# A change to a kernel

A Trainium2 kernel in Tile for eight cores. Each change is traced through the code before it is run; then its result is given, and at the end why.

## The inputs

From the reference program:

~~~python
D_MODEL = 1024
BATCH = 1
SEQ = 1024
DEPTH = 2
GRID_W = 64
CTX_LEN = 256
N_MIXERS = 4
MIX_CONV = 0
MIX_POOL = 1
MIX_MLA = 2
MIX_CHUNK = 3
BRANCH = D_MODEL
EPS = 1e-6
CONV_WIDTH = 31
POOL_WINDOWS = (2, 4, 8, 16)
POOL_GROUP = BRANCH // len(POOL_WINDOWS)
MLA_HEADS = D_MODEL // 128
MLA_NOPE = 128
MLA_ROPE = 64
MLA_V = 128
MLA_Q_RANK = 3 * D_MODEL // 8
MLA_KV_RANK = D_MODEL // 4
MLA_KVC = MLA_KV_RANK + MLA_ROPE
MLA_SCALE = (MLA_NOPE + MLA_ROPE) ** -0.5
ROPE_THETA = 10000.0
Q_BLOCK = 128
CHUNK = 128
CHUNK_GROUPS = 8
CHUNK_GC = BRANCH // CHUNK_GROUPS
kernel_name = 'hybrid_interleaved_diffusion_block'
_drawn_inputs = setup_float32
def setup_float32(seed: int = 0) -> dict:
    key = jax.random.key(0)
    ks = iter(jax.random.split(key, 40))
    def nrm(shape, s):
        return jax.random.normal(next(ks), shape, jnp.float32) * s
    nA, nB, nC, nD = (_n_layers_of(k) for k in range(N_MIXERS))
    D, E = D_MODEL, BRANCH
    HQK = MLA_HEADS * (MLA_NOPE + MLA_ROPE)
    HKV = MLA_HEADS * (MLA_NOPE + MLA_V)
    HV = MLA_HEADS * MLA_V
    return {
        'x': nrm((BATCH, SEQ, D), 1.0),
        'c': nrm((BATCH, D), 1.0),
        'ctx': nrm((BATCH, CTX_LEN, D), 1.0),
        'c_ctx': nrm((D,), 1.0),
        'norm_g': 1.0 + nrm((DEPTH, D), 0.05),
        'w_mod': nrm((DEPTH, D, 3 * D), 0.5 * D ** -0.5),
        'b_mod': nrm((DEPTH, 3 * D), 0.01),
        'cv_w_in': nrm((nA, D, 3 * E), D ** -0.5),
        'cv_dw': nrm((nA, CONV_WIDTH, E), CONV_WIDTH ** -0.5),
        'cv_db': nrm((nA, E), 0.01),
        'cv_ln_g': 1.0 + nrm((nA, E), 0.05),
        'cv_ln_b': nrm((nA, E), 0.01),
        'cv_w_out': nrm((nA, E, D), E ** -0.5),
        'pl_w_in': nrm((nB, D, 2 * E), D ** -0.5),
        'pl_w_grp': nrm((nB, len(POOL_WINDOWS), POOL_GROUP, POOL_GROUP), POOL_GROUP ** -0.5),
        'pl_scale': 1.0 + nrm((nB, E), 0.05),
        'pl_w_out': nrm((nB, E, D), E ** -0.5),
        'ml_w_in': nrm((nC, D, MLA_KVC + MLA_Q_RANK + HV), D ** -0.5),
        'ml_q_norm': 1.0 + nrm((nC, MLA_Q_RANK), 0.05),
        'ml_kv_norm': 1.0 + nrm((nC, MLA_KV_RANK), 0.05),
        'ml_w_uq': nrm((nC, MLA_Q_RANK, HQK), MLA_Q_RANK ** -0.5),
        'ml_w_ukv': nrm((nC, MLA_KV_RANK, HKV), MLA_KV_RANK ** -0.5),
        'ml_nope_norm': 1.0 + nrm((nC, 2, MLA_NOPE), 0.05),
        'ml_rope_norm': 1.0 + nrm((nC, 2, MLA_ROPE), 0.05),
        'ml_w_out': nrm((nC, HV, D), HV ** -0.5),
        'ch_w_in': nrm((nD, D, 3 * E), D ** -0.5),
        'ch_ln_g': 1.0 + nrm((nD, E), 0.05),
        'ch_ln_b': nrm((nD, E), 0.01),
        'ch_w_s': nrm((nD, CHUNK_GROUPS, CHUNK, CHUNK), CHUNK ** -0.5),
        'ch_b_s': 1.0 + nrm((nD, CHUNK, CHUNK_GROUPS), 0.05),
        'ch_w_out': nrm((nD, E, D), E ** -0.5),
    }
def setup_float32(seed=0):
    import zlib
    import numpy as np
    out = dict(_drawn_inputs(seed))
    spreads = {}
    factors = {'norm_g': 3.738,
     'b_mod': 6.801,
     'cv_db': 8.0,
     'cv_ln_g': 8.0,
     'cv_ln_b': 33.185,
     'pl_scale': 6.262}
    for name, (base, spread) in spreads.items():
        noise = np.random.default_rng([zlib.crc32(name.encode()), seed]).standard_normal(out[name].shape)
        drawn = base * np.exp(spread * noise) if base else spread * noise
        out[name] = jnp.asarray(drawn.astype(out[name].dtype))
    for name, factor in factors.items():
        out[name] = (out[name] * factor).astype(out[name].dtype)
    return out
def setup_inputs():
    return {k: jnp.asarray(v).astype(jnp.bfloat16) for k, v in setup_float32(0).items()}
~~~

## The kernel

This version passes the check below.

~~~python
import numpy as np
import ml_dtypes
import concourse.bass as bass
from concourse import mybir
from concourse.libnrt import PhysicalAddress, get_dma_mask_from_physical, logical_to_physical_core_id
BF = mybir.dt.bfloat16
F32 = mybir.dt.float32
ACT = mybir.ActivationFunctionType
ALU = mybir.AluOpType
AX = ("core_a", "core_b", "hbm")
EPS = 1e-6
P = 128
H = 144
def input_shard_spec():
    return {
        "x": (None, AX, None),
        "w_mod": (None, None, AX),
        "b_mod": (None, AX),
        "cv_dw": (None, None, AX),
        "cv_db": (None, AX),
    }
def _consts():
    bf = ml_dtypes.bfloat16
    cm = np.zeros((P, 256), np.float32)
    cm[:, :P] = np.eye(P)
    cm[np.arange(P), P + np.arange(P) % 32] = 1
    L = 1024
    tab = np.zeros((8, P, 544), np.float32)
    for core in range(8):
        t = core * P + np.arange(P)
        for g in range(4):
            h = 1 << g
            tab[core, :, g * P:(g + 1) * P] = 1.0 / (np.minimum(t + h, L) - np.maximum(t - h, 0))
        for w in range(2):
            i = core * P - 8 + 16 * w + np.arange(P)
            tab[core, :, 512 + w] = (i >= 0) & (i < L)
        for i in range(8):
            if core > 0:
                tab[core, (core - 1) * 16 + 8 + i, 514 + i] = 1
            if core < 7:
                tab[core, (core + 1) * 16 + i, 522 + i] = 1
    return cm.astype(bf), tab.reshape(8 * P, 544).astype(bf)
def kernel(tc, ins, outs):
    nc = tc.nc
    out = outs[0]
    cm_np, tab_np = _consts()
    cm_d = nc.inline_tensor(cm_np, name="cmask")
    tab_d = nc.inline_tensor(tab_np, name="ctab")
    G8 = [list(range(8))]
    V, S, T, PL = nc.vector, nc.scalar, nc.tensor, nc.gpsimd
    dma = nc.sync.dma_start
    dma2 = nc.scalar.dma_start
    pools = [tc.tile_pool(name="sb", bufs=1), tc.tile_pool(name="ps", bufs=8, space=bass.MemoryType.PSUM)]
    sb, pp = [p.__enter__() for p in pools]
    def st(shape, dt=BF, name=None, tag=None):
        return sb.tile(shape, dt, name=name, tag=tag or name)
    def ps(dt=F32, name="psb"):
        return pp.tile([P, 512 if dt == F32 else 1024], dt, name=name, tag="ps")
    def after(a, b, sync=False):
        cls = mybir.DependencyClass.Sync if sync else mybir.DependencyClass.NoSync
        tc.add_manual_dep(a.ins, b.ins.name, mybir.DependencyInfo(cls, mybir.DependencyReason.DATA), reason="order")
        return a
    vrc = st([8, P], BF, "vrc")
    vra = st([22, P], BF, "vra")
    cm = st([P, 256], BF, "cm")
    xo = st([P, 1024], BF, "xo")
    wm = [st([P, 8, 384], BF, f"wm{i}") for i in range(2)]
    wmr = [ins["w_mod"][i].rearrange("(k p) n -> p k n", p=P) for i in range(2)]
    dma(out=xo[:], in_=ins["x"][0])
    dma2(out=cm[:], in_=cm_d[:, :])
    dma(out=wm[0][:], in_=wmr[0])
    dma(out=vrc[:], in_=ins["c"][0].rearrange("(k p) -> k p", p=P))
    ident = cm[:, 0:P]
    mask = cm[:, P:P + 32]
    ones = st([P, P], BF, "ones")
    V.memset(ones[:], 1.0)
    onesf = st([P, P], F32, "onesf")
    PL.memset(onesf[:], 1.0)
    nhalf = st([P, 2], F32, "nhalf")
    V.memset(nhalf[:], -0.5)
    warm = st([P, 1], BF, "warm")
    S.activation(warm[:], ones[:, 0:1], ACT.Silu)
    dma(out=vra[0:16, :], in_=ins["norm_g"][:, :].rearrange("a (k p) -> (a k) p", p=P))
    dma(out=vra[16:22, :], in_=ins["b_mod"][:, :].rearrange("a (m p) -> (a m) p", p=P))
    xe = st([16, 1024], BF, "xe")
    pid = nc.sync.partition_id()
    w0 = st([P, 8, 3, P], BF, "w0")
    wi = ins["cv_w_in"][0].rearrange("(k p) n -> p k n", p=P)
    def load_w0(j):
        return dma(out=w0[:, :, j, :], in_=wi[:, :, bass.ds(pid * P + j * 1024, P)])
    load_w0(1)
    dma(out=xe[0:8, :], in_=ins["x"][0, 0:8, :])
    dma(out=xe[8:16, :], in_=ins["x"][0, 120:128, :])
    vrb = st([32, P], BF, "vrb")
    PL.memset(vrb[:], 0.0)
    dwr = st([31, P], BF, "dwr")
    dma(out=dwr[:], in_=ins["cv_dw"][0])
    dma(out=vrb[0:8, :], in_=ins["cv_ln_g"][0].rearrange("(k p) -> k p", p=P))
    dma(out=vrb[8:16, :], in_=ins["cv_ln_b"][0].rearrange("(k p) -> k p", p=P))
    dma(out=vrb[24:25, :], in_=ins["cv_db"][:, :])
    marks = st([P, 16], BF, "marks")
    nmark = [0]
    def mark():
        n = nmark[0]
        nmark[0] += 1
        return after(PL.memset(marks[0:1, n:n + 1], 0.0), cc.last_trigger)
    xg = [st([P, 8, 2, P], BF, f"xg{i}") for i in range(4)]
    modg = [st([P, 8, 3], F32, f"modg{i}") for i in range(2)]
    edg = st([P, 1024], BF, "edg")
    sgr = st([P, 8, H], BF, "sgr")
    yrx = st([P, 8, H + 4], BF, "yrx")
    V.memset(yrx[:], 1.0)
    yr = yrx[:, :, 2:H + 2]
    shared = xg + modg + [edg, sgr, yrx]
    ctx = tc.collective(replica_groups=G8, shared_outs=[t[:] for t in shared], sems=len(shared) + 4)
    cc = ctx.__enter__()
    sem = {id(t): s for t, s in zip(shared, cc.sems)}
    fsem = cc.sems[len(shared):]
    def gather(dst, src, pat):
        inc = cc.remote_dma_broadcast_einops(dst[:], src, remote_sem=sem[id(dst)], repeat=pat)
        cc.wait_inc(sem[id(dst)], inc, acquire=[dst[:]])
        return mark()
    def a2a(dst, src_tile):
        src = src_tile[:]
        src = bass.AP(src.tensor, src.offset, [list(src.ap[0]), [P, 8], [1, H]])
        view = dst[:, :, 2:H + 2] if dst is yrx else dst[:]
        inc = cc.remote_dma_broadcast_einops(view, src, remote_sem=sem[id(dst)],
                                             rearrange="R p S f -> S p R f")
        cc.wait_inc(sem[id(dst)], inc, acquire=[dst[:]])
        return mark()
    def spin(n, src, dep=None, w=512):
        pj = ps(F32, "pj")
        for _ in range(n):
            r = T.matmul(pj[:, 0:w], ident, src, start=True, stop=True)
            if dep is not None:
                after(r, dep)
        return r
    ss2 = st([P, 2], F32, "ss2")
    ssx = st([P, 1], F32, "ssx")
    junk = st([P, 512], BF, "junk")
    junk2 = st([P, 512], BF, "junk2")
    S.activation(junk[:], xo[:, 0:512], ACT.Square, accum_out=ss2[:, 0:1])
    V.scalar_tensor_tensor(junk2[:], xo[:, 512:1024], 1.0, xo[:, 512:1024], ALU.mult, ALU.mult, accum_out=ss2[:, 1:2])
    V.tensor_tensor(ssx[:], ss2[:, 0:1], ss2[:, 1:2], ALU.add)
    rx = st([P, 1], F32, "rx")
    V.tensor_scalar(rx[:], ssx[:], 1.0 / 1024, EPS, ALU.mult, ALU.add)
    PL.tensor_tensor(rx[:], rx[:], nhalf[:, 0:1], ALU.pow)
    xh = st([P, 1024], BF, "xh")
    xs = st([P, 8, P], BF, "xs")
    def send_x(i):
        c = slice(256 * i, 256 * i + 256)
        V.tensor_scalar(xh[:, c], xo[:, c], rx[:], None, ALU.mult)
        tp = ps(BF, "tp")
        for j in range(2):
            T.transpose(tp[:, j * P:(j + 1) * P], xh[:, (2 * i + j) * P:(2 * i + j + 1) * P], ident)
        (S.copy if i == 1 else V.tensor_copy)(xs[:, 2 * i:2 * i + 2, :].rearrange("p k f -> p (k f)"), tp[:, 0:256])
        return gather(xg[i], xs[:, 2 * i:2 * i + 2, :], "R p k f -> S p R k f")
    cp0 = send_x(0)
    tv = ps(BF, "tv")
    T.transpose(tv[:, 0:8], vrc[:, :], ident[0:8, 0:8])
    vecc = st([P, 8], F32, "vecc")
    V.tensor_copy(vecc[:], tv[:, 0:8])
    tva = ps(BF, "tva")
    lasttva = T.transpose(tva[:, 0:22], vra[:, :], ident[0:22, 0:22])
    sc_ = st([P, 8], BF, "silc")
    vec = st([P, 22], F32, "vec")
    V.tensor_copy(vec[:], tva[:, 0:22])
    silc = S.activation(sc_[:], vecc[:], ACT.Silu)
    mods = [st([P, 3], F32, f"mods{i}") for i in range(2)]
    def mod(i, dep=None, vdep=None):
        pm = ps(F32, "pm")
        for m in range(3):
            for k in range(8):
                r = T.matmul(pm[:, m:m + 1], wm[i][:, k, m * P:(m + 1) * P], sc_[:, k:k + 1], start=k == 0, stop=k == 7)
                if m == 0 and k == 7:
                    pm1 = r
                if dep is not None:
                    after(r, dep)
        m = V.tensor_tensor(mods[i][:], pm[:, 0:3], vec[:, 16 + 3 * i:19 + 3 * i], ALU.add)
        if vdep is not None:
            after(m, vdep)
        gather(modg[i], mods[i][:], "R p m -> S p R m")
        return r, pm1
    def mod_vec(i, dep=None):
        A = st([P, 8], F32, f"A{i}")
        mg = modg[i][:].rearrange("p r m -> p (r m)")
        a = V.scalar_tensor_tensor(A[:], mg[:, 8:16], 1.0, vec[:, 8 * i:8 + 8 * i], ALU.add, ALU.mult)
        if dep is not None:
            after(a, dep)
        return A, mg[:, 0:8], mg[:, 16:24]
    pmm, pm1 = mod(0)
    A0, sh0, gt0 = mod_vec(0)
    after(load_w0(0), pmm, True)
    send_x(1)
    send_x(2)
    cp3 = send_x(3)
    gather(edg, xe[:], "R p f -> S (R p) f")
    after(load_w0(2), cp3, True)
    xT = st([P, 8, H], BF, "xT")
    tp = ps(BF, "tp")
    for k in range(8):
        lasttp = T.transpose(tp[:, k * P:(k + 1) * P], xo[:, k * P:(k + 1) * P], ident)
    pdw = ps(F32, "pdw")
    for p in range(4):
        for j in range(4):
            m = T.matmul(pdw[32 * p:32 * p + 32, 8 * j:8 * j + 8], dwr[:, 32 * j:32 * j + 32], ident[0:31, p:32:4],
                         start=True, stop=True, tile_position=(0, 32 * p), skip_group_check=True)
            after(m, lasttp)
    lasttp = spin(1, xo[:, 0:256], m, 256)
    S.copy(xT[:, :, 8:136], tp[:, :].rearrange("p (k f) -> p k f", k=8))
    after(dma(out=wm[1][:], in_=wmr[1]), cp3, True)
    tab = st([P, 544], BF, "tab")
    after(dma(out=tab[:], in_=tab_d[bass.ds(pid * P, P), :]), cp3, True)
    sel = tab[:, 514:530]
    wo0 = st([P, 8, 1024], BF, "wo0")
    wo1 = st([P, 8, 1024], BF, "wo1")
    wpl = st([P, 8, 2048], BF, "wpl")
    wgrp = st([P, 4, 2, 256], BF, "wgrp")
    plr = st([8, P], BF, "plr")
    wo0r = ins["cv_w_out"][0].rearrange("(k p) n -> p k n", p=P)
    wo1r = ins["pl_w_out"][0].rearrange("(k p) n -> p k n", p=P)
    wplr = ins["pl_w_in"][0].rearrange("(k p) n -> p k n", p=P)
    for hh in range(2):
        s4 = slice(4 * hh, 4 * hh + 4)
        after(dma(out=wo0[:, s4, :], in_=wo0r[:, s4, :]), cp3, True)
    after(dma(out=plr[:], in_=ins["pl_scale"][0].rearrange("(k p) -> k p", p=P)), cp3, True)
    after(dma(out=wpl[:, 0:2, 0:1024], in_=wplr[:, 0:2, 0:1024]), cp3, True)
    sh0b = st([P, 8], BF, "sh0b")
    V.tensor_copy(sh0b[:], sh0)
    w0s = st([P, 3, 8, P], BF, "w0s")
    def scale_w0(j, k0=0, k1=8, dep=None):
        for k in range(k0, k1):
            w = V.tensor_scalar(w0s[:, j, k, :], w0[:, k, j, :], A0[:, k:k + 1], None, ALU.mult)
            if j == 2:
                after(w, dep or bacp)
        return w
    bias0 = st([P, 3], F32, "bias0")
    scale_w0(1)
    lasts0 = scale_w0(0)
    onw = st([P, 512], BF, "onw")
    PL.memset(onw[:], 1.0)
    pin = [[ps(F32, "pin") for _ in range(2)] for _ in range(2)]
    def inproj(acc, j, h, i, last=True):
        r = None
        for kk in range(2):
            k = 2 * i + kk
            r = T.matmul(acc[:, :], w0s[:, j, k, :], xg[i][:, 4 * h:4 * h + 4, kk, :], start=k == 0, stop=last and k == 7)
        return r
    def inproj_h(h, i):
        inproj(pin[h][1], 1, h, i)
        r = inproj(pin[h][0], 0, h, i, False)
        if i == 3:
            r = T.matmul(pin[h][0][:, :], dba[:], onw[:], start=False, stop=True)
        return r
    pb0 = ps(F32, "pb0")
    def bias_mm(n, j, dep):
        for k in range(8):
            m = T.matmul(pb0[:, n:n + 1], w0[:, k, j, :], sh0b[:, k:k + 1], start=k == 0, stop=k == 7, skip_group_check=True)
            after(m, dep)
        return m
    for h in range(2):
        r = after(inproj(pin[h][1], 1, h, 0), lasttp)
    tvb = ps(BF, "tvb")
    after(T.transpose(tvb[:, 0:32], vrb[:, :], ident[0:32, 0:32]), r)
    pinb = bias_mm(0, 1, r)
    for h in range(2):
        pin0 = inproj(pin[h][0], 0, h, 0, False)
    pin1 = bias_mm(2, 0, pin0)
    for i in (1, 2):
        for h in range(2):
            inproj_h(h, i)
    V.tensor_scalar(bias0[:, 0:1], pb0[:, 0:1], 0.5, None, ALU.mult)
    V.tensor_copy(bias0[:, 2:3], pb0[:, 2:3])
    dba = st([P, P], BF, "dba")
    bacp = V.tensor_scalar(dba[:], ident, bias0[:, 2:3], None, ALU.mult)
    vecb = st([P, 32], F32, "vecb")
    V.tensor_copy(vecb[:], tvb[:, 0:32])
    lng, lnb, db = vecb[:, 0:8], vecb[:, 8:16], vecb[:, 24:25]
    dwt = st([P, 4, 8], BF, "dwt")
    S.copy(dwt[:].rearrange("p j q -> p (j q)"), pdw[:, 0:32])
    w4 = st([P, 4, 8, 32], BF, "w4")
    for j in range(4):
        after(V.tensor_tensor(w4[:, j], dwt[:, j, :].unsqueeze(2).broadcast_to([P, 8, 32]),
                              mask.unsqueeze(1).broadcast_to([P, 8, 32]), ALU.mult), lasts0)
    scale_w0(2, 0, 4)
    inproj_h(0, 3)
    lastb1 = inproj(pin[1][1], 1, 1, 3)
    YW = 1024 + 32
    y4 = st([P, 4, YW], BF, "y4")
    PL.memset(y4[:, :, 0:16], 0.0)
    PL.memset(y4[:, :, 1024:YW], 0.0)
    th = st([P, 1024], BF, "th")
    ygp = st([P, 4 + 1024 + 8], BF, "ygp")
    PL.memset(ygp[:, 0:4], 0.0)
    PL.memset(ygp[:, 1028:1036], 0.0)
    sgp = st([P, 1024 + 16], BF, "sgp")
    ycp = st([P, 1024 + 16], BF, "ycp")
    for t in (sgp, ycp):
        PL.memset(t[:, 0:8], 0.0)
        PL.memset(t[:, 1032:1040], 0.0)
    def glu(h):
        sl = slice(512 * h, 512 * h + 512)
        a = S.activation(th[:, sl], pin[h][1][:, :], ACT.Tanh, scale=0.5, bias=bias0[:, 0:1])
        d = V.scalar_tensor_tensor(ygp[:, 4 + 512 * h:516 + 512 * h], th[:, sl], 1.0, pin[h][0][:, :], ALU.add, ALU.mult)
        return a, d
    def rep_mm(acc, j, n0, off, n):
        for p in range(4):
            rows = slice(0, P) if n < 512 else slice(32 * j, 32 * j + 32)
            m = T.matmul(acc[32 * p:32 * p + 32, n0:n0 + n], ident[rows, 32 * j:32 * j + 32], ygp[rows, off + p:off + p + n],
                         start=True, stop=True, tile_position=(rows.start, 32 * p), skip_group_check=True)
            after(m, order[0])
        return m
    pgc = {}
    def gmm(h, ks, dep):
        if h not in pgc:
            pgc[h] = ps(F32, "pgc")
        for k in ks:
            m = T.matmul(pgc[h][:, :], w0s[:, 2, k, :], xg[k // 2][:, 4 * h:4 * h + 4, k % 2, :], start=k == 0, stop=k == 7)
            after(m, dep)
        return m
    def gact(h):
        return after(S.activation(sgp[:, 8 + 512 * h:520 + 512 * h], pgc[h][:, :], ACT.Silu, bias=bias0[:, 1:2]), lastcp)
    def evict(h, pys, plan, adep, vdep):
        for j in range(4):
            dst = y4[:, j, 12 + 512 * h:524 + 512 * h]
            if plan[j] == "A":
                adep = after(S.copy(dst, pys[j][:, :]), adep)
            else:
                vdep = after(V.tensor_copy(dst, pys[j][:, :]), vdep)
        return adep, vdep
    order = [gmm(0, range(2), lastb1)]
    _, lastd = glu(0)
    pys = [ps(F32, "py") for _ in range(4)]
    for j in range(4):
        lastrep = rep_mm(pys[j], j, 0, 1, 512)
    for kk in range(2):
        after(T.matmul(pin[1][0][:, :], w0s[:, 0, 6 + kk, :], xg[3][:, 4:8, kk, :], start=False, stop=False), lastrep)
    lastab = after(T.matmul(pin[1][0][:, :], dba[:], onw[:], start=False, stop=True), lastrep)
    bias_mm(1, 2, lastab)
    lasta, d1 = glu(1)
    lastcp, lastd = evict(0, pys, "AAAV", lasta, lastd)
    after(d1, lastd)
    order[0] = gmm(0, range(2, 3), lastab)
    order[0], _ = mod(1, order[0], d1)
    pys = [ps(F32, "py") for _ in range(4)]
    for j in range(4):
        lastrep = rep_mm(pys[j], j, 0, 513, 512)
    lastcp, lastd = evict(1, pys, "VAVA", lastcp, d1)
    order[0] = lastrep
    for c0, cn in ((0, 480), (480, 272), (752, 272)):
        pc = ps(F32, "pc")
        for q in range(8):
            for j in range(4):
                lastc = T.matmul(pc[32 * j:32 * j + 32, 0:cn], w4[:, j, q, :], y4[:, j, c0 + 4 * q:c0 + 4 * q + cn],
                                 start=q == 0, stop=q == 7, tile_position=(0, 32 * j))
                after(lastc, order[0])
        if c0 == 0:
            py = ps(F32, "py")
            order[0] = lastc
            for j in range(4):
                order[0] = rep_mm(py, j, 4 * j, 1025, 4)
            lastd = after(V.tensor_copy(y4[:, :, 1036:1040], py[:, 0:16].rearrange("p (j c) -> p j c", j=4)), lastd)
            lastd = after(V.tensor_copy(bias0[:, 1:2], pb0[:, 1:2]), lastd)
            scale_w0(2, 4, 8, lastd)
        if c0 == 480:
            yev = V.tensor_scalar(ycp[:, 8 + c0:8 + c0 + cn], pc[:, 0:cn], 0.5, db, ALU.mult, ALU.add)
        else:
            S.activation(ycp[:, 8 + c0:8 + c0 + cn], pc[:, 0:cn], ACT.Identity, scale=0.5, bias=db)
    evm = a2a(yrx, ycp)
    gmm(0, range(3, 8), lastc)
    gact(0)
    g1m = gmm(1, range(4), lastc)
    gt1 = modg[1][:].rearrange("p r m -> p (r m)")[:, 16:24]
    dgt = st([P, 8, P], BF, "dgt")
    after(V.tensor_tensor(dgt[:], ident.unsqueeze(1).broadcast_to([P, 8, P]), gt1.unsqueeze(2).broadcast_to([P, 8, P]), ALU.mult), yev)
    gtb = st([P, 1024], BF, "gtb")
    idA, idB = ident, cm[:, 112:128]
    def gram(pq, src, k):
        a, b = src[:, k, 0:P], src[:, k, 16:H]
        T.matmul(pq[:, 0:P], a, a, start=k == 0, stop=k == 7, skip_group_check=True)
        return T.matmul(pq[:, P:H], b, src[:, k, P:H], start=False, stop=k == 7, skip_group_check=True)
    ids = st([P, P], BF, "ids")
    after(V.tensor_scalar(ids[:], ident, 1.0 / 1024, None, ALU.mult), lasts0)
    def diag_of(pq, dst, add):
        V.scalar_tensor_tensor(junk[:, P:H], pq[:, P:H], 1024 * add, ids[:, 112:128], ALU.add, ALU.mult, accum_out=dst[:, 1:2])
        V.scalar_tensor_tensor(junk[:, 0:P], pq[:, 0:P], 1024 * add, ids[:], ALU.add, ALU.mult, accum_out=dst[:, 0:1])
    val = st([P, 2], F32, "val")
    after(V.tensor_copy(val[:], tab[:, 512:514]), yev)
    def spread(col, dt, name, dep=None, vdep=None, adep=None):
        d = st([P, H], dt, name)
        v = V.tensor_scalar(d[:, 0:P], idA, col[:, 0:1], None, ALU.mult)
        if vdep is not None:
            after(v, vdep)
        if adep is None:
            PL.tensor_scalar(d[:, P:H], idB, col[:, 1:2], None, ALU.mult)
        else:
            after(S.activation(d[:, P:H], idB, ACT.Copy, scale=col[:, 1:2]), adep)
        pb = ps(F32, "pb")
        r = T.matmul(pb[:, 0:H], (ones if dt == BF else onesf)[:], d[:], start=True, stop=True)
        if dep is not None:
            after(r, dep)
        return pb[:, 0:H], r
    pgr = ps(F32, "pgr")
    for r in range(8):
        m = T.matmul(pgr[:, 0:P + 1], yrx[:, r, 2:P + 2], yrx[:, r, 1:P + 2], start=r == 0, stop=r == 7, skip_group_check=True)
        after(m, g1m)
        lastgr = T.matmul(pgr[:, P + 1:H + 2], yrx[:, r, 18:H + 2], yrx[:, r, P + 2:H + 3], start=False, stop=r == 7,
                          skip_group_check=True)
    gmm(1, range(4, 8), lastgr)
    g1a = gact(1)
    mu = st([P, 2], F32, "mu")
    m2 = st([P, 2], F32, "m2")
    rs = st([P, 2], F32, "rs")
    V.tensor_scalar(mu[:], pgr[:, 0:H + 2:H + 1], 1.0 / 1024, None, ALU.mult)
    V.scalar_tensor_tensor(m2[:], mu[:], 1.0, mu[:], ALU.mult, ALU.mult)
    diag_of(pgr[:, 1:H + 1], rs, EPS)
    for w in range(2):
        eps = V.tensor_scalar(rs[:, w:w + 1], rs[:, w:w + 1], m2[:, w:w + 1], EPS, ALU.subtract, ALU.max)
    rsp = PL.tensor_tensor(rs[:], rs[:], nhalf[:], ALU.pow)
    evg = a2a(sgr, sgp)
    after(cc.last_trigger, rsp)
    gtcs = []
    pmu, pbm = spread(mu, BF, "dmu", None, eps)
    mub = st([P, H], BF, "mub")
    mubc = V.tensor_copy(mub[:], pmu)
    for h in range(2):
        pgt = ps(F32, "pgt")
        after(T.matmul(pgt[:, :], ones[:], dgt[:, 4 * h:4 * h + 4, :], start=True, stop=True), pbm)
        gtc = S.copy(gtb[:, 512 * h:512 * h + 512], pgt[:, :])
        gtcs.append(gtc)
    spin(2, w0s[:, 0, 0:4, :], pbm)
    u = st([P, 8, H], BF, "u")
    def u_sub(q, E):
        s2 = slice(2 * q, 2 * q + 2)
        return E.tensor_tensor(u[:, s2], yr[:, s2], mub[:].unsqueeze(1).broadcast_to([P, 2, H]), ALU.subtract)
    prs, pbr = spread(rs, BF, "drs", None, mubc, g1a)
    u_sub(0, V)
    u_sub(1, V)
    after(u_sub(2, PL), evg)
    after(u_sub(3, PL), evg)
    for g in gtcs:
        after(g, g1a)
    rsb = st([P, H], BF, "rsb")
    rsc = V.tensor_copy(rsb[:], prs)
    ph = ps(F32, "ph")
    for k in range(8):
        m = T.matmul(ph[:, 16 * k:16 * k + 16], edg[:, k * P:(k + 1) * P], sel, start=True, stop=True)
        after(m, pbr)
    tpl = ps(BF, "tpl")
    after(T.transpose(tpl[:, 0:8], plr[:, :], ident[0:8, 0:8]), m)
    pls = st([P, 8], F32, "pls")
    spin(4, w0s[:, 0, 0:4, :], pbr)
    z = st([P, 8, H], BF, "z")
    po = [ps(F32, "po") for _ in range(3)]
    def reg(banks, d, w):
        return banks[d // 3][:, (d % 3) * w:(d % 3 + 1) * w]
    vchain = [rsc]
    achain = [gtcs[-1]]
    def vc(x):
        vchain[0] = after(x, vchain[0])
        return x
    def ac(x):
        achain[0] = after(x, achain[0])
    def z_mult(q):
        s2 = slice(2 * q, 2 * q + 2)
        if q == 0:
            for k in range(2):
                vc(V.tensor_tensor(u[:, k, :], u[:, k, :], rsb[:], ALU.mult))
        else:
            vc(V.tensor_tensor(u[:, s2], u[:, s2], rsb[:].unsqueeze(1).broadcast_to([P, 2, H]), ALU.mult))
        if q % 2:
            for k in (2 * q, 2 * q + 1):
                vc(V.tensor_scalar(u[:, k, :], u[:, k, :], lng[:, k:k + 1], lnb[:, k:k + 1], ALU.mult, ALU.add))
            ac(S.activation(z[:, s2], u[:, s2], ACT.Silu))
        else:
            for k in (2 * q, 2 * q + 1):
                ac(S.activation(z[:, k, :], u[:, k, :], ACT.Silu, scale=lng[:, k:k + 1], bias=lnb[:, k:k + 1]))
    def z_gate(k0, k1):
        zl = V.tensor_tensor(z[:, k0:k1], z[:, k0:k1], sgr[:, k0:k1], ALU.mult)
        vc(zl)
        kd = [(k, d) for k in range(k0, k1) for d in range(8)]
        if k1 == 8:
            kd = [(k, d) for ds in ((0, 1, 2), (3, 4, 5), (6, 7)) for k in (6, 7) for d in ds]
        for k, d in kd:
            if 1:
                T.matmul(reg(po, d, H), wo0[:, k, d * P:(d + 1) * P], z[:, k, :], start=k == 0 and d % 3 == 0, stop=k == 7,
                         skip_group_check=True)
        return zl
    z_mult(0)
    z_mult(1)
    z_gate(0, 1)
    z_gate(1, 2)
    z_mult(2)
    z_gate(2, 4)
    z_mult(3)
    z_gate(4, 6)
    zl = z_gate(6, 8)
    A1, sh1, _ = mod_vec(1, zl)
    x1a = st([P, 8, H], BF, "x1a")
    x1n = st([P, 8, P + 4], BF, "x1n")
    after(V.tensor_copy(x1n[:, :, P:P + 1], sh1.unsqueeze(2)), zl)
    ph3 = ph[:, 0:P].rearrange("p (k f) -> p k f", k=8)
    after(V.tensor_copy(pls[:], tpl[:, 0:8]), zl)
    after(V.tensor_copy(xT[:, :, 0:8], ph3[:, :, 0:8]), zl)
    after(V.tensor_copy(xT[:, :, 136:144], ph3[:, :, 8:16]), zl)
    for hh, k0, k1, dep in ((0, 2, 4, evm), (0, 4, 5, evm), (0, 5, 8, evg), (1, 0, 4, evg), (1, 4, 8, evg)):
        after(dma(out=wpl[:, k0:k1, 1024 * hh:1024 * hh + 1024], in_=wplr[:, k0:k1, 1024 * hh:1024 * hh + 1024]), dep, True)
    after(dma(out=wgrp[:], in_=ins["pl_w_grp"][0].rearrange("g (c p) n -> p g c n", p=P)), evg, True)
    after(dma(out=wo1[:, 4:8, :], in_=wo1r[:, 4:8, :]), evg, True)
    for hh in range(2):
        c5 = slice(512 * hh, 512 * hh + 512)
        after(dma(out=wo1[:, 0:4, c5], in_=wo1r[:, 0:4, c5]), evg, True)
    x1t = st([P, 8, H], BF, "x1t")
    GW = P + 1
    pv = {g: ps(F32, "pv") for g in (1, 3, 2, 0)}
    pr = ps(F32, "pr")
    def v_mm(g, ks):
        for k in ks:
            for n in range(2):
                c = 2 * g + n
                m = T.matmul(pv[g][:, n * H:(n + 1) * H], wpl[:, k, c * P:(c + 1) * P], x1a[:, k, :],
                             start=k == 0 and n == 0, stop=k == 7, skip_group_check=True)
        return m
    for d in range(8):
        V.scalar_tensor_tensor(x1t[:, d, :], reg(po, d, H), gt0[:, d:d + 1], xT[:, d, :], ALU.mult, ALU.add)
        S.activation(x1a[:, d, :], x1t[:, d, :], ACT.Copy, scale=A1[:, d:d + 1])
        gram(pr, x1t, d)
        if d >= 5:
            for g in (1, 3, 2, 0):
                v_mm(g, (d - 5,))
    for g in (1, 3, 2, 0):
        v_mm(g, (3,))
    x1r = st([P, 1024], BF, "x1r")
    r1 = st([P, 2], F32, "r1")
    diag_of(pr, r1, EPS)
    V.tensor_scalar(r1[:, 1:2], r1[:, 1:2], EPS, None, ALU.max)
    PL.tensor_tensor(r1[:], r1[:], nhalf[:], ALU.pow)
    dr1 = st([P, H], BF, "dr1")
    V.tensor_scalar(dr1[:, 0:P], idA, r1[:, 0:1], val[:, 0:1], ALU.mult, ALU.mult)
    V.tensor_scalar(dr1[:, P:H], idB, r1[:, 1:2], val[:, 1:2], ALU.mult, ALU.mult)
    v_mm(1, range(4, 8))
    lastv = v_mm(3, range(4, 8))
    pb1 = ps(F32, "pb1")
    after(T.matmul(pb1[:, 0:H], ones[:], dr1[:], start=True, stop=True), lastv)
    r1b = st([P, H], BF, "r1b")
    V.tensor_copy(r1b[:], pb1[:, 0:H])
    for g in (2, 0):
        v_mm(g, range(4, 8))
    bias1 = st([P, 8], F32, "bias1")
    sg1 = st([P, 8, P], BF, "sg1")
    vt = st([P, 8, H], BF, "vt")
    vr = st([P, 8, H], BF, "vr")
    s_a = st([P, 8, H], BF, "s_a")
    s_b = st([P, 8, H], BF, "s_b")
    pd = st([P, 8, P], BF, "pd")
    def v_evict(g):
        t2 = slice(2 * g, 2 * g + 2)
        S.copy(vr[:, t2], pv[g][:, 0:2 * H].rearrange("p (n f) -> p n f", n=2))
        V.tensor_tensor(vt[:, t2], vr[:, t2],
                        r1b[:].unsqueeze(1).broadcast_to([P, 2, H]), ALU.mult)
    def pooled(g):
        t2 = slice(2 * g, 2 * g + 2)
        E = PL if g == 1 else V
        cur, lo, hi, sh = vt, 0, H, 1
        nxt = s_a
        for lev in range(g + 1):
            a = 1 if lev == 0 else sh // 2
            b = 0 if lev == 0 else sh // 2
            lo2, hi2 = lo + a, hi - b
            E.tensor_tensor(nxt[:, t2, lo2:hi2], cur[:, t2, lo2 - a:hi2 - a], cur[:, t2, lo2 + b:hi2 + b], ALU.add)
            cur, nxt = nxt, (s_b if nxt is s_a else s_a)
            lo, hi, sh = lo2, hi2, sh * 2
        E.tensor_tensor(nxt[:, t2, 8:136], cur[:, t2, 8:136],
                        tab[:, g * P:(g + 1) * P].unsqueeze(1).broadcast_to([P, 2, P]), ALU.mult)
        E.tensor_tensor(pd[:, t2], nxt[:, t2, 8:136], vt[:, t2, 8:136], ALU.subtract)
    for hh in range(4):
        s2 = slice(2 * hh, 2 * hh + 2)
        V.tensor_tensor(x1n[:, s2, 0:P], x1a[:, s2, 8:136], r1b[:, 8:136].unsqueeze(1).broadcast_to([P, 2, P]), ALU.mult)
    v_evict(1)
    pooled(1)
    def gate_mm(pq, g, n, dep=None):
        c = 2 * g + n
        for k in range(8):
            r = T.matmul(pq[:, n * GW:(n + 1) * GW], wpl[:, k, 1024 + c * P:1024 + (c + 1) * P], x1n[:, k, 0:GW],
                         start=k == 0, stop=k == 7, skip_group_check=True)
            if dep is not None:
                after(r, dep)
        return r
    def gate_act(pq, g, n0=0, n1=2):
        pq3 = pq[:, 0:2 * GW].rearrange("p (n f) -> p n f", n=2)
        S.copy(bias1[:, 2 * g + n0:2 * g + n1].unsqueeze(2), pq3[:, n0:n1, P:P + 1])
        for n in range(n0, n1):
            c = 2 * g + n
            S.activation(sg1[:, c, :], pq3[:, n, 0:P], ACT.Silu, bias=bias1[:, c:c + 1])
    for g in (3, 2, 1):
        pq = ps(F32, "pq")
        for n in range(2):
            lastq = gate_mm(pq, g, n)
        gate_act(pq, g)
    pq = ps(F32, "pq")
    lastq = gate_mm(pq, 0, 0, lastq)
    pqx = ps(F32, "pq")
    gate_act(pq, 0, 0, 1)
    v_evict(3)
    pooled(3)
    v_evict(2)
    v_evict(0)
    pooled(2)
    pooled(0)
    y1 = st([P, 8, P], BF, "y1")
    def grp(g, dep):
        pw = ps(F32, "pw")
        for n in range(2):
            for c in range(2):
                r = T.matmul(pw[:, n * P:(n + 1) * P], wgrp[:, g, c, n * P:(n + 1) * P], pd[:, 2 * g + c, :],
                             start=c == 0, stop=c == 1, skip_group_check=True)
                after(r, dep)
        for n in range(2):
            c = 2 * g + n
            V.scalar_tensor_tensor(y1[:, c, :], pw[:, P * n:P * n + P], pls[:, c:c + 1], sg1[:, c, :], ALU.mult, ALU.mult)
        return r
    lastq = grp(2, grp(3, lastq))
    lastq = gate_mm(pqx, 0, 1, lastq)
    gate_act(pqx, 0, 1, 2)
    lastq = grp(0, grp(1, lastq))
    fs = st([P, 1024], BF, "fs")
    og = st([P, 1024], BF, "og")
    groups = ((0, 1), (2, 3), (4, 5), (6, 7))
    pf = [ps(F32, "pf") for _ in range(4)]
    KA, KB = (6, 7, 4, 5), (2, 3, 0, 1)
    prev = [lastq]
    def out_mm(q, ks):
        c = slice(256 * q, 256 * q + 256)
        ptr = ps(BF, "ptr")
        for d in (2 * q, 2 * q + 1):
            prev[0] = after(T.transpose(ptr[:, (d % 2) * P:(d % 2 + 1) * P], x1t[:, d, 8:136], ident), prev[0])
        S.copy(x1r[:, c], ptr[:, 0:256])
        for k in ks:
            r = T.matmul(pf[q][:, 0:256], y1[:, k, :], wo1[:, k, c], start=k == 6, stop=k == 1)
            if prev[0] is not None:
                after(r, prev[0])
            prev[0] = r
        if 1 in ks:
            o = V.tensor_tensor(og[:, c], pf[q][:, 0:256], gtb[:, c], ALU.mult)
            if lastf:
                after(o, lastf[-1])
            lastf.append(V.tensor_tensor(fs[:, c], og[:, c], x1r[:, c], ALU.add))
    lastf = []
    out_mm(0, KA + KB)
    out_mm(1, KA + KB)
    out_mm(2, KA + KB)
    out_mm(3, KA + KB)
    orow = out[0].rearrange("(r p) n -> p r n", p=P)
    def slot(q, r0, r1):
        ds = groups[q]
        return xg[min(q, 3)][:, r0:r1, ds[0] % 2:ds[0] % 2 + len(ds)].rearrange("p r k f -> p r (k f)")
    for arm in tc.SwitchCoreId([mybir.EngineType.Pool, mybir.EngineType.SP]):
        me = arm.logical % 8
        base = arm.logical - me
        def phys(r):
            return logical_to_physical_core_id(base + r, arm.node_id_4, trn_type="TRN2")
        masks = [get_dma_mask_from_physical(phys(r), phys(0)) for r in range(8)]
        pa = PhysicalAddress.from_phys(phys(0), node_id=arm.node_id_4)
        for q, ds in enumerate(groups):
            c = slice(P * ds[0], P * (ds[-1] + 1))
            if me:
                cc.remote_dma(slot(q, me, me + 1)[:, 0], fs[:, c], remote_sem=fsem[q],
                              pid=pa.pnc, routing_id=pa.rid, dma_engine_mask=masks[me])
            else:
                cc.wait_inc(fsem[q], sum(bin(m).count("1") for m in masks[1:]), acquire=[slot(q, 0, 8)])
        if not me:
            def own(c):
                dma(out=out[0, 0:P, c], in_=fs[:, c])
            def others(q):
                ds = groups[q]
                dma(out=orow[:, 1:8, P * ds[0]:P * (ds[-1] + 1)], in_=slot(q, 1, 8))
            own(slice(0, 512))
            others(0)
            others(1)
            own(slice(512, 1024))
            others(2)
            others(3)
    ctx.__exit__(None, None, None)
    for p in reversed(pools):
        p.__exit__(None, None, None)
~~~

## The check

Each version is built for the chip and then run in the instruction-level simulator with its race detector on. The run must end, and the outputs must be finite and agree with the reference within bounds. A version can fail by a data race, a semaphore race, a deadlock, NaN or inf, wrong values, a read of memory that it has not written, or a refusal by the build. The simulator fills memory that was never written with NaN and refuses most reads of bytes that still belong to an earlier tile. Tile gives a tile its slot at its first write; tiles of one tag take their slots in the order in which the code first writes them, while other ready work may be reordered; a deadlock over slots is found when the kernel is built. The race detector takes semaphore waits and drains, with what follows from them, as order. Queue order serves between TensorE's matmuls and transposes, except in the row-tile case below; on another engine it does not order a compute instruction's write after an earlier compute instruction's read, whatever the distance. It also counts as data races, when nothing orders them, two engines on one PSUM bank and 32-partition quadrant, reads included; two matmuls from different row tiles of one tiling mode into one bank and quadrant; and two Pool instructions in which different Q7 cores both read or both write the same 16 partitions, the cores being counted from each operand's start partition. A wait on an engine's compute instruction covers its earlier compute instructions. Most reads of SBUF or PSUM bytes last written under another tensor's name are refused, padding included.

## Change 1, to the kernel above

~~~diff
--- before.py
+++ after.py
@@ -216,14 +216,13 @@
     wo1 = st([P, 8, 1024], BF, "wo1")
     wpl = st([P, 8, 2048], BF, "wpl")
     wgrp = st([P, 4, 2, 256], BF, "wgrp")
-    plr = st([8, P], BF, "plr")
+    plsb = st([P, 1024], BF, "plsb")
     wo0r = ins["cv_w_out"][0].rearrange("(k p) n -> p k n", p=P)
     wo1r = ins["pl_w_out"][0].rearrange("(k p) n -> p k n", p=P)
     wplr = ins["pl_w_in"][0].rearrange("(k p) n -> p k n", p=P)
     for hh in range(2):
         s4 = slice(4 * hh, 4 * hh + 4)
         after(dma(out=wo0[:, s4, :], in_=wo0r[:, s4, :]), cp3, True)
-    after(dma(out=plr[:], in_=ins["pl_scale"][0].rearrange("(k p) -> k p", p=P)), cp3, True)
     after(dma(out=wpl[:, 0:2, 0:1024], in_=wplr[:, 0:2, 0:1024]), cp3, True)
     sh0b = st([P, 8], BF, "sh0b")
     V.tensor_copy(sh0b[:], sh0)
@@ -386,6 +385,7 @@
         V.scalar_tensor_tensor(junk[:, 0:P], pq[:, 0:P], 1024 * add, ids[:], ALU.add, ALU.mult, accum_out=dst[:, 0:1])
     val = st([P, 2], F32, "val")
     after(V.tensor_copy(val[:], tab[:, 512:514]), yev)
+    drsb = []
     def spread(col, dt, name, dep=None, vdep=None, adep=None):
         d = st([P, H], dt, name)
         v = V.tensor_scalar(d[:, 0:P], idA, col[:, 0:1], None, ALU.mult)
@@ -394,7 +394,7 @@
         if adep is None:
             PL.tensor_scalar(d[:, P:H], idB, col[:, 1:2], None, ALU.mult)
         else:
-            after(S.activation(d[:, P:H], idB, ACT.Copy, scale=col[:, 1:2]), adep)
+            drsb.append(after(S.activation(d[:, P:H], idB, ACT.Copy, scale=col[:, 1:2]), adep))
         pb = ps(F32, "pb")
         r = T.matmul(pb[:, 0:H], (ones if dt == BF else onesf)[:], d[:], start=True, stop=True)
         if dep is not None:
@@ -439,16 +439,13 @@
     after(u_sub(2, PL), evg)
     after(u_sub(3, PL), evg)
     for g in gtcs:
-        after(g, g1a)
+        after(g, drsb[0])
     rsb = st([P, H], BF, "rsb")
     rsc = V.tensor_copy(rsb[:], prs)
     ph = ps(F32, "ph")
     for k in range(8):
         m = T.matmul(ph[:, 16 * k:16 * k + 16], edg[:, k * P:(k + 1) * P], sel, start=True, stop=True)
         after(m, pbr)
-    tpl = ps(BF, "tpl")
-    after(T.transpose(tpl[:, 0:8], plr[:, :], ident[0:8, 0:8]), m)
-    pls = st([P, 8], F32, "pls")
     spin(4, w0s[:, 0, 0:4, :], pbr)
     z = st([P, 8, H], BF, "z")
     po = [ps(F32, "po") for _ in range(3)]
@@ -500,12 +497,15 @@
     x1n = st([P, 8, P + 4], BF, "x1n")
     after(V.tensor_copy(x1n[:, :, P:P + 1], sh1.unsqueeze(2)), zl)
     ph3 = ph[:, 0:P].rearrange("p (k f) -> p k f", k=8)
-    after(V.tensor_copy(pls[:], tpl[:, 0:8]), zl)
     after(V.tensor_copy(xT[:, :, 0:8], ph3[:, :, 0:8]), zl)
-    after(V.tensor_copy(xT[:, :, 136:144], ph3[:, :, 8:16]), zl)
-    for hh, k0, k1, dep in ((0, 2, 4, evm), (0, 4, 5, evm), (0, 5, 8, evg), (1, 0, 4, evg), (1, 4, 8, evg)):
+    xtc = after(V.tensor_copy(xT[:, :, 136:144], ph3[:, :, 8:16]), zl)
+    for g in range(4):
+        after(V.tensor_tensor(wgrp[:, g], wgrp[:, g], plsb[:, 256 * g:256 * g + 256].unsqueeze(1).broadcast_to([P, 2, 256]),
+                              ALU.mult), xtc)
+    after(dma(out=wgrp[:], in_=ins["pl_w_grp"][0].rearrange("g (c p) n -> p g c n", p=P)), evm, True)
+    after(dma(out=plsb[:], in_=ins["pl_scale"][:, :].broadcast_to([P, 1024])), evm, True)
+    for hh, k0, k1, dep in ((0, 2, 4, evg), (0, 4, 8, evg), (1, 0, 4, evg), (1, 4, 8, evg)):
         after(dma(out=wpl[:, k0:k1, 1024 * hh:1024 * hh + 1024], in_=wplr[:, k0:k1, 1024 * hh:1024 * hh + 1024]), dep, True)
-    after(dma(out=wgrp[:], in_=ins["pl_w_grp"][0].rearrange("g (c p) n -> p g c n", p=P)), evg, True)
     after(dma(out=wo1[:, 4:8, :], in_=wo1r[:, 4:8, :]), evg, True)
     for hh in range(2):
         c5 = slice(512 * hh, 512 * hh + 512)
@@ -615,9 +615,9 @@
                 r = T.matmul(pw[:, n * P:(n + 1) * P], wgrp[:, g, c, n * P:(n + 1) * P], pd[:, 2 * g + c, :],
                              start=c == 0, stop=c == 1, skip_group_check=True)
                 after(r, dep)
-        for n in range(2):
-            c = 2 * g + n
-            V.scalar_tensor_tensor(y1[:, c, :], pw[:, P * n:P * n + P], pls[:, c:c + 1], sg1[:, c, :], ALU.mult, ALU.mult)
+        for a, b in ((0, 1), (1, 2)) if g == 0 else ((0, 2),):
+            t2 = slice(2 * g + a, 2 * g + b)
+            V.tensor_tensor(y1[:, t2], pw[:, P * a:P * b].rearrange("p (n f) -> p n f", n=b - a), sg1[:, t2], ALU.mult)
         return r
     lastq = grp(2, grp(3, lastq))
     lastq = gate_mm(pqx, 0, 1, lastq)
~~~

### Trace

1. The diff, hunk by hunk.
 - Tile hunk: `plr` ([8, P] BF) and its DMA go. `plsb` ([P, 1024] BF, 2048 bytes per partition) appears.
 - `drsb = []`, and in `spread` the ScalarE activation that fills `d[:, P:H]` is appended to it.
 - The two `gtcs` copies get `after(g, drsb[0])` in place of `after(g, g1a)`.
 - The `tpl` transpose (one tile of tag "ps") and the `pls` tile are removed.
 - The `pls` copy is removed. `xtc` names the second halo copy into `xT`. Four VectorE `tensor_tensor` on `wgrp[:, g]` and `plsb` are added. The `wgrp` DMA moves up to `evm`, a `plsb` DMA is added, and the `wpl` pieces become four, all on `evg`.
 - `grp`: the `scalar_tensor_tensor` with `pls` becomes a `tensor_tensor` of `pw` and `sg1`, split in two for g == 0.

2. Space. `plsb` adds 2048 bytes and removes a 256-byte and a 32-byte tile before padding. The growth is small. The four largest families are `wpl` 32768, `wo0` and `wo1` 32768, `xg` 16384 and `wm` 12288, about 92 KiB in all. The rest are smaller; the version before the change passes, so with a growth this small an overflow is not likely.

3. `drsb[0]`: which activation is it? `spread(mu, BF, "dmu", None, eps)` passes no `adep`, so it takes the Pool arm. `spread(rs, BF, "drs", None, mubc, g1a)` takes the ScalarE arm, so the list holds exactly one entry when `drsb[0]` is read.

4. Can the edge from the `gtc` copies to that activation form a cycle? The activation reads `col[:, 1:2]` of `rs` and `idB`, and writes `d[:, P:H]`. It waits on `g1a` and on the Pool `pow`. None of these needs `gtb` or a `pgt` bank. The `prs` bank is claimed after both `pgt` banks and the spin bank, but the activation does not need that bank. The edge points at an instruction traced later, as `after(d1, lastd)` also does. `mubc` is the VectorE copy of `pmu`, which depends on `eps` and a matmul, not on `gtb`. `achain` starts from `gtcs[-1]`, which follows the activation, so the chain runs forward. No cycle.

5. PSUM tag "ps". `tpl` leaves the rotation, so `po` and later tiles are claimed one place earlier. Its only reader, the copy into `pls`, leaves with it, and no remaining line names `tpl`. The `spin` after it still depends on `pbr`. `ph` is still read by the two `xT` copies. In `grp`, `pls` is no longer used. No dangling name.

6. The new VectorE multiply, shapes. `wgrp[:, g]` is [P, 2, 256]; `plsb[:, 256 * g:256 * g + 256].unsqueeze(1).broadcast_to([P, 2, 256])` matches. Both are bf16 in SBUF and start at partition 0, so the quadrant hazard of the Trainium skill's VectorE page does not arise. For g = 0 it covers columns 0:256, for g = 1 256:512, for g = 3 768:1024. The column is the output channel inside the group, which is what `pls[:, c:c + 1]` with c = 2g + n scaled. The algebra of folding the scale into the weights is right.

7. Who writes those bytes, before the first read? Question: does a DMA fill `wgrp` and `plsb` ahead of the multiply? The lines stand in this order:
 `after(V.tensor_tensor(wgrp[:, g], wgrp[:, g], plsb[...]...), xtc)` for g = 0, 1, 2, 3,
 then `after(dma(out=wgrp[:], ...), evm, True)`,
 then `after(dma(out=plsb[:], in_=ins["pl_scale"][:, :].broadcast_to([P, 1024])), evm, True)`.
 A search upwards for `wgrp` finds only `wgrp = st([P, 4, 2, 256], BF, "wgrp")`, and for `plsb` only its `st(...)`. `st` calls `sb.tile` and writes nothing. The original `wgrp` DMA stood below this place and has only moved up to just below the loop.

8. What dependencies follow? Accesses are tracked in traced order. At g = 0 the multiply reads `wgrp[:, 0]` and `plsb[:, 0:256]` with no earlier writer, so no read-after-write edge can exist. The later `plsb` DMA overwrites bytes that were read, so it gets a write-after-read edge: it waits for the multiplies. The `wgrp` DMA likewise waits for the four multiplies that read and wrote `wgrp`. The order is therefore forced: multiply first, load second. The manual edges `xtc` and `evm` add nothing that would put the load first.

9. Could the scheduler lift the DMA above the multiply? The write-after-read and write-after-write edges of step 8 forbid it, on every schedule. `plsb` has in addition no write at all before its read; its slot is given at the first write, which is the DMA traced later. The read is thus of a tile that holds nothing, whether the build notices the missing slot or the simulator meets never-written bytes.

10. What else would follow? The `wgrp` DMA would then replace the product with the raw `pl_w_grp`, so `grp` would compute without `pl_scale`; that scale has factor 6.262 in the inputs, so the pooled branch would be far too small. That is a wrong-values fault, but it is met later. NaN in the product would be overwritten by the DMA before `grp` reads it, so it does not reach the output.

11. DMA hunk. The `wpl` pieces are (0, 2:4), (0, 4:8), (1, 0:4), (1, 4:8), with `wpl[:, 0:2, 0:1024]` loaded earlier. All k = 0..7 of both halves are covered, and the first readers, `v_mm`, are traced afterwards. The broadcast source of the `plsb` DMA repeats reads only, which the Trainium skill's DMA page allows.

12. `grp` hunk. For g = 3, `pw[:, 0:256]` viewed as [P, 2, 128] meets `sg1[:, 6:8]`; for g = 0 two pieces take n = 0 and n = 1. There is one PSUM input and one SBUF input, and a bf16 output in SBUF. The late `gate_act(pqx, 0, 1, 2)` is traced before `grp(0, ...)`, so `sg1[:, 1]` is written by then.

13. Weighing. Certain on every schedule and met first: the g = 0 multiply reads `plsb` and `wgrp` before any write. Later and secondary: `wgrp` ends unscaled. No race or cycle was found. The forecast is a refusal for a read of unwritten memory, with a smaller chance that it is reported in some other form.

Verdict before the run: it reads memory that it has not written, or goes out of bounds (chance of passing: 2 in 100).

### Result

The version read memory that it had not written, or went out of bounds.

~~~text
concourse.bass_interp.WorkerFailure: Worker process crashed during simulation: 1 (exit code 1), 2 (exit code 1), 6 (exit code 1), 7 (exit code 1), 8 (exit code 1)
Worker 1 raised RuntimeError: Attempt to read data for sbuf tensor wgrp_276 (id: 48) accessed memory that's uninitialized
(The other workers' errors are in this exception's `raised`, and on stderr.)
~~~

## Trying a fix

Steps 7 to 9 found this fault: the message's `wgrp_276` is the `wgrp` that the VectorE multiply reads before its DMA is traced. The loop has to stand below the `wgrp` and `plsb` DMAs, which also cures the unscaled `wgrp` of step 10.

~~~diff
--- before.py
+++ after.py
@@ -500,9 +500,9 @@
     after(V.tensor_copy(xT[:, :, 0:8], ph3[:, :, 0:8]), zl)
     xtc = after(V.tensor_copy(xT[:, :, 136:144], ph3[:, :, 8:16]), zl)
+    after(dma(out=wgrp[:], in_=ins["pl_w_grp"][0].rearrange("g (c p) n -> p g c n", p=P)), evm, True)
+    after(dma(out=plsb[:], in_=ins["pl_scale"][:, :].broadcast_to([P, 1024])), evm, True)
     for g in range(4):
         after(V.tensor_tensor(wgrp[:, g], wgrp[:, g], plsb[:, 256 * g:256 * g + 256].unsqueeze(1).broadcast_to([P, 2, 256]),
                               ALU.mult), xtc)
-    after(dma(out=wgrp[:], in_=ins["pl_w_grp"][0].rearrange("g (c p) n -> p g c n", p=P)), evm, True)
-    after(dma(out=plsb[:], in_=ins["pl_scale"][:, :].broadcast_to([P, 1024])), evm, True)
     for hh, k0, k1, dep in ((0, 2, 4, evg), (0, 4, 8, evg), (1, 0, 4, evg), (1, 4, 8, evg)):
         after(dma(out=wpl[:, k0:k1, 1024 * hh:1024 * hh + 1024], in_=wplr[:, k0:k1, 1024 * hh:1024 * hh + 1024]), dep, True)
~~~

Each multiply now gets read-after-write edges from both DMAs, and the `grp` matmuls wait for the product. The DMAs wait for `evm`, which needs none of the four multiplies, so no cycle arises. Space and PSUM claims stay as they were. What remains is one more bf16 rounding of the scaled weights, and any fault in the end of the kernel that the early stop hid; both weigh little. Chance of passing: 90 in 100.

The patched version passed the check.

The run confirms the moved loop as a whole: the build accepts the new order, and the outputs stay within bounds despite the extra bf16 rounding. It does not measure that rounding, and the patched version was not run on a chip. The patch cures the fault and gives up no part of the change, though VectorE work queued behind the multiplies may wait for both loads. By the same rule the loop could stand just above the first `grp` call; that was not run.

## Why change 1 failed

The deciding rule comes from how Tile derives dependencies: a read depends on writes traced before it, and a later write of the same bytes waits for that read. Before the change, the `wgrp` load stood above its first reader, the matmul in `grp`, and nothing wrote `wgrp` in place.

A chip would be harmed too (not run): the raw load lands after the product, so `grp` works without `pl_scale`.

The trace in hindsight. Steps 7 and 8 decided it, and they hold. Step 9 left open how the fault would be reported, as a missing slot or as unwritten bytes; the run shows the simulator refusing unwritten bytes. The message does not name `plsb`, which was equally unwritten. The second fault, the unscaled weights of step 10, goes with the same move in the patched version. That version's pass also bears out, for the simulator, steps 4, 5, 11 and 12 on the `drsb[0]` edge, the removed `tpl`, the `wpl` pieces and the `grp` split, though no run tested any of them alone.

To carry over. When a change adds a read of a loaded tile, in place or not, or moves the load or a reader, check that the load is traced above every read that needs its data. A manual edge to some other instruction does not make a load traced later come first.
